# Rework of the feed-forward hidden-activation transpose path: staging buffers, where the halves are rejoined, and issue order of its copies and DMAs

A Trainium2 kernel in Tile, reviewed for correctness before it was run.

## The reference

~~~python
import math
import jax, jax.numpy as jnp
from jax import lax
import numpy as np
D_MODEL = 1024
BATCH = 1
SEQ = 256
DEPTH = 2
GRID_W = 64
NA_HEADS = 8
NA_HEAD_DIM = 64
NA_WIN_ROWS = 8
NA_WIN_COLS = 16
NA_QCOL_BLOCK = NA_WIN_COLS
NA_KCOL_BLOCK = 2 * NA_WIN_COLS
SW_HEADS = 8
SW_KV_HEADS = 2
SW_HEAD_DIM = 64
SW_WINDOW = 128
SW_BLOCK = 128
REL_BUCKETS = 32
REL_MAX_DIST = 128
D_FF = 2816
N_BRANCHES = 2
EPS = 1e-6
NEG = -1e30
NA_WIDTH = NA_HEADS * NA_HEAD_DIM
SW_Q_WIDTH = SW_HEADS * SW_HEAD_DIM
SW_KV_WIDTH = SW_KV_HEADS * SW_HEAD_DIM
IN_WIDTH = 3 * NA_WIDTH + SW_Q_WIDTH + 2 * SW_KV_WIDTH + N_BRANCHES * D_MODEL
kernel_name = "hybrid_natten_swa_macaron_encoder"
def rms_norm(x, g):
    xf = x.astype(jnp.float32)
    y = xf * lax.rsqrt(jnp.mean(xf * xf, axis=-1, keepdims=True) + EPS)
    return (y * g.astype(jnp.float32)).astype(x.dtype)
def swiglu(x, w_gate, w_up, w_down):
    return (jax.nn.silu(x @ w_gate) * (x @ w_up)) @ w_down
def t5_bucket(rel):
    nb = REL_BUCKETS // 2
    max_exact = nb // 2
    n = np.abs(rel)
    large = max_exact + (np.log(np.maximum(n, 1) / max_exact)
                         / np.log(REL_MAX_DIST / max_exact) * (nb - max_exact)).astype(np.int32)
    large = np.minimum(large, nb - 1)
    return ((rel > 0) * nb + np.where(n < max_exact, n, large)).astype(np.int32)
def neighbourhood_attention(q, k, v, rpb):
    B, S, H, dh = q.shape
    rows = S // GRID_W
    kr = min(NA_WIN_ROWS, rows)
    ncb = GRID_W // NA_QCOL_BLOCK
    r = np.arange(rows)
    row_start = np.clip(r - kr // 2, 0, rows - kr)
    key_rows = row_start[:, None] + np.arange(kr)
    cb = np.arange(ncb)
    kcol_start = np.clip(cb * NA_QCOL_BLOCK - NA_WIN_COLS // 2, 0, GRID_W - NA_KCOL_BLOCK)
    key_cols = kcol_start[:, None] + np.arange(NA_KCOL_BLOCK)
    key_idx = (key_rows[:, None, :, None] * GRID_W + key_cols[None, :, None, :])
    key_idx = key_idx.reshape(rows, ncb, kr * NA_KCOL_BLOCK)
    kg = k[:, key_idx]
    vg = v[:, key_idx]
    qb = q.reshape(B, rows, ncb, NA_QCOL_BLOCK, H, dh)
    s = jnp.einsum('brcqhd,brckhd->bhrcqk', qb, kg).astype(jnp.float32) / math.sqrt(dh)
    q_cols = cb[:, None] * NA_QCOL_BLOCK + np.arange(NA_QCOL_BLOCK)
    q_col_start = np.clip(q_cols - NA_WIN_COLS // 2, 0, GRID_W - NA_WIN_COLS)
    kc = key_cols[:, None, :]
    col_ok = (kc >= q_col_start[..., None]) & (kc < q_col_start[..., None] + NA_WIN_COLS)
    row_idx = key_rows - r[:, None] + NA_WIN_ROWS - 1
    col_idx = np.clip(kc - q_cols[..., None] + NA_WIN_COLS - 1, 0, 2 * NA_WIN_COLS - 2)
    bias = rpb[:, row_idx[:, None, None, :, None], col_idx[None, :, :, None, :]]
    bias = bias.reshape(H, rows, ncb, NA_QCOL_BLOCK, kr * NA_KCOL_BLOCK)
    mask = np.broadcast_to(col_ok[None, :, :, None, :],
                           (rows, ncb, NA_QCOL_BLOCK, kr, NA_KCOL_BLOCK))
    mask = mask.reshape(rows, ncb, NA_QCOL_BLOCK, kr * NA_KCOL_BLOCK)
    s = jnp.where(mask, s + bias.astype(jnp.float32), NEG)
    p = jax.nn.softmax(s, axis=-1)
    o = jnp.einsum('bhrcqk,brckhd->brcqhd', p.astype(v.dtype), vg)
    return o.reshape(B, S, H * dh)
def sliding_window_gqa(q, k, v, rel_bias, sink):
    B, S, _, dh = q.shape
    nb = S // SW_BLOCK
    rep = SW_HEADS // SW_KV_HEADS
    qb = q.reshape(B, nb, SW_BLOCK, SW_KV_HEADS, rep, dh)
    pad = ((0, 0), (SW_BLOCK, SW_BLOCK), (0, 0), (0, 0))
    kp = jnp.pad(k, pad).reshape(B, nb + 2, SW_BLOCK, SW_KV_HEADS, dh)
    vp = jnp.pad(v, pad).reshape(B, nb + 2, SW_BLOCK, SW_KV_HEADS, dh)
    kb = jnp.concatenate([kp[:, :-2], kp[:, 1:-1], kp[:, 2:]], axis=2)
    vb = jnp.concatenate([vp[:, :-2], vp[:, 1:-1], vp[:, 2:]], axis=2)
    s = jnp.einsum('bnqgrd,bnkgd->bgrnqk', qb, kb).astype(jnp.float32) / math.sqrt(dh)
    a = np.arange(SW_BLOCK)[:, None]
    j = np.arange(3 * SW_BLOCK)[None, :]
    rel = j - SW_BLOCK - a
    kpos = (np.arange(nb)[:, None, None] - 1) * SW_BLOCK + j[None]
    mask = (np.abs(rel)[None] <= SW_WINDOW) & (kpos >= 0) & (kpos < S)
    bias = rel_bias.astype(jnp.float32).reshape(SW_KV_HEADS, rep, 1, SW_BLOCK, 3 * SW_BLOCK)
    s = jnp.where(mask, s + bias, NEG)
    sink_b = sink.astype(jnp.float32).reshape(SW_KV_HEADS, rep, 1, 1, 1)
    m = jnp.maximum(s.max(axis=-1, keepdims=True), sink_b)
    e = jnp.exp(s - m)
    p = e / (e.sum(axis=-1, keepdims=True) + jnp.exp(sink_b - m))
    o = jnp.einsum('bgrnqk,bnkgd->bnqgrd', p.astype(v.dtype), vb)
    return o.reshape(B, S, SW_HEADS * dh)
def setup_inputs(seed: int = 0) -> dict:
    key = jax.random.key(seed)
    ks = jax.random.split(key, 24)
    L, D, F = DEPTH, D_MODEL, D_FF
    nrm = lambda k, shape, fan: jax.random.normal(k, shape, jnp.float32) * fan ** -0.5
    gain = lambda k, shape: 1.0 + 0.05 * jax.random.normal(k, shape, jnp.float32)
    return {
        "x": jax.random.normal(ks[0], (BATCH, SEQ, D), jnp.float32),
        "ffn1_norm": gain(ks[1], (L, D)),
        "ffn1_w_gate": nrm(ks[2], (L, D, F), D),
        "ffn1_w_up": nrm(ks[3], (L, D, F), D),
        "ffn1_w_down": nrm(ks[4], (L, F, D), F),
        "mix_norm": gain(ks[5], (L, D)),
        "w_in": nrm(ks[6], (L, D, IN_WIDTH), D),
        "b_gate": 0.01 * jax.random.normal(ks[7], (L, N_BRANCHES * D), jnp.float32),
        "na_q_norm": gain(ks[8], (L, NA_HEAD_DIM)),
        "na_k_norm": gain(ks[9], (L, NA_HEAD_DIM)),
        "na_rpb": 0.1 * jax.random.normal(ks[10], (L, NA_HEADS, 2 * NA_WIN_ROWS - 1, 2 * NA_WIN_COLS - 1), jnp.float32),
        "sw_q_norm": gain(ks[11], (L, SW_HEAD_DIM)),
        "sw_k_norm": gain(ks[12], (L, SW_HEAD_DIM)),
        "sw_sink": 0.5 * jax.random.normal(ks[13], (L, SW_HEADS), jnp.float32),
        "t5_rel_table": 0.1 * jax.random.normal(ks[14], (REL_BUCKETS, SW_HEADS), jnp.float32),
        "w_branch_na": nrm(ks[15], (L, NA_WIDTH, D), NA_WIDTH),
        "w_branch_sw": nrm(ks[16], (L, SW_Q_WIDTH, D), SW_Q_WIDTH),
        "w_out": nrm(ks[17], (L, D, D), D),
        "ffn2_norm": gain(ks[18], (L, D)),
        "ffn2_w_gate": nrm(ks[19], (L, D, F), D),
        "ffn2_w_up": nrm(ks[20], (L, D, F), D),
        "ffn2_w_down": nrm(ks[21], (L, F, D), F),
    }
def reference(x, ffn1_norm, ffn1_w_gate, ffn1_w_up, ffn1_w_down, mix_norm, w_in, b_gate,
              na_q_norm, na_k_norm, na_rpb, sw_q_norm, sw_k_norm, sw_sink, t5_rel_table,
              w_branch_na, w_branch_sw, w_out, ffn2_norm, ffn2_w_gate, ffn2_w_up, ffn2_w_down):
    B, S, D = x.shape
    rel = np.arange(3 * SW_BLOCK)[None, :] - SW_BLOCK - np.arange(SW_BLOCK)[:, None]
    t5_bias = jnp.transpose(t5_rel_table[t5_bucket(rel)], (2, 0, 1))
    splits = np.cumsum([NA_WIDTH, NA_WIDTH, NA_WIDTH, SW_Q_WIDTH, SW_KV_WIDTH, SW_KV_WIDTH])
    for l in range(DEPTH):
        x = x + 0.5 * swiglu(rms_norm(x, ffn1_norm[l]), ffn1_w_gate[l], ffn1_w_up[l], ffn1_w_down[l])
        h = rms_norm(x, mix_norm[l])
        z = h @ w_in[l]
        qa, ka, va, qs, ks_, vs, zg = jnp.split(z, splits, axis=-1)
        qa = rms_norm(qa.reshape(B, S, NA_HEADS, NA_HEAD_DIM), na_q_norm[l])
        ka = rms_norm(ka.reshape(B, S, NA_HEADS, NA_HEAD_DIM), na_k_norm[l])
        va = va.reshape(B, S, NA_HEADS, NA_HEAD_DIM)
        o_na = neighbourhood_attention(qa, ka, va, na_rpb[l])
        qs = rms_norm(qs.reshape(B, S, SW_HEADS, SW_HEAD_DIM), sw_q_norm[l])
        ks_ = rms_norm(ks_.reshape(B, S, SW_KV_HEADS, SW_HEAD_DIM), sw_k_norm[l])
        vs = vs.reshape(B, S, SW_KV_HEADS, SW_HEAD_DIM)
        o_sw = sliding_window_gqa(qs, ks_, vs, t5_bias, sw_sink[l])
        g = jax.nn.sigmoid((zg + b_gate[l]).astype(jnp.float32)).astype(x.dtype)
        g = g.reshape(B, S, N_BRANCHES, D)
        merged = g[:, :, 0] * (o_na @ w_branch_na[l]) + g[:, :, 1] * (o_sw @ w_branch_sw[l])
        x = x + merged @ w_out[l]
        x = x + 0.5 * swiglu(rms_norm(x, ffn2_norm[l]), ffn2_w_gate[l], ffn2_w_up[l], ffn2_w_down[l])
    return x
_drawn_inputs = setup_inputs
def setup_inputs(seed=0):
    import zlib
    import numpy as np
    out = dict(_drawn_inputs(seed))
    spreads = {}
    factors = {'mix_norm': 3.535,
     'b_gate': 8.0,
     'na_q_norm': 7.693,
     'na_k_norm': 7.227,
     'na_rpb': 4.069,
     'sw_q_norm': 8.0,
     'sw_k_norm': 8.0,
     'sw_sink': 8.0,
     't5_rel_table': 6.912}
    for name, (base, spread) in spreads.items():
        noise = np.random.default_rng([zlib.crc32(name.encode()), seed]).standard_normal(out[name].shape)
        drawn = base * np.exp(spread * noise) if base else spread * noise
        out[name] = __import__('jax').numpy.asarray(drawn.astype(out[name].dtype))
    for name, factor in factors.items():
        out[name] = (out[name] * factor).astype(out[name].dtype)
    return out
~~~

## The kernel before

This version passed the check below.

~~~python
import math
from contextlib import ExitStack
import numpy as np
import concourse.bass as bass
import concourse.tile as tile
from concourse import mybir
from concourse.masks import make_identity
from concourse._compat import with_exitstack
F32 = mybir.dt.float32
F32R = mybir.dt.float32r
I32 = mybir.dt.int32
BF16 = mybir.dt.bfloat16
U16 = mybir.dt.uint16
AF = mybir.ActivationFunctionType
ALU = mybir.AluOpType
AX = mybir.AxisListType
PSUM = bass.MemoryType.PSUM
DRAM = bass.MemoryType.DRAM
P = 128
D = 1024
S = 256
L = 2
FF = 2816
T = S // P
KD = D // P
FC = 256
NFC = FF // FC
NH = 8
DH = 64
GW = 64
ROWS = S // GW
NRC = 31
NRR = 15
HB = NRR * NRC
T2W = 5 * NRC + GW
EPS = 1e-6
NEG = -1e30
RING = 6
RAW = 4
LAG = 3
NORM_LAG, QK_LAG, P_LAG, V_LAG, M_LAG = 4.0, 16, 10, 7.5, 5.5
MORE = {"Q1": 2, ("sw", 4): 1.5, ("na", 4): 2, ("na", 5): 1.5}
ORDER = ("Q0 Q1 K0 K1 q1 q0 a5 k0 a5 k1 a3 v0 a1 a5 v1 a3 g0 a1 a5 g1 a4 g2 a0 g3 a0 a4 g4 a1 a5 g5 a4 "
         "g6 a0 g7")
FMAX = 3.0e38
IN_W = 4352
HEAD = 128
PLAN = "SFGFGGFGGSS"
PREP = {3: 1, 5: 3, 7: 6}
PREP_FIRST = {5: 1, 7: 3, 8: 6}
NS = sum(kind != "S" for kind in PLAN)
@with_exitstack
def hybrid_encoder(ctx, tc, x, w_gu1, w_d1, w_in, b_gate, qk_gain, rpb, sink, t5,
                   w_bna, w_bsw, w_out, w_gu2, w_d2, c_mask, c_band, out):
    nc = tc.nc
    const = ctx.enter_context(tc.tile_pool(name="const", bufs=1))
    ring = ctx.enter_context(tc.tile_pool(name="ring", bufs=1))
    act = ctx.enter_context(tc.tile_pool(name="act", bufs=1))
    small = ctx.enter_context(tc.tile_pool(name="small", bufs=4))
    ps_g = ctx.enter_context(tc.tile_pool(name="ps_g", bufs=2, space=PSUM))
    ps_acc = ctx.enter_context(tc.tile_pool(name="ps_acc", bufs=1, space=PSUM))
    ps_tp = ctx.enter_context(tc.tile_pool(name="ps_tp", bufs=2, space=PSUM))
    dram = ctx.enter_context(tc.tile_pool(name="dram", bufs=1, space=DRAM))
    def pad(pool, name, nbytes):
        nc.vector.memset(pool.tile([P, nbytes // 4], F32, name=name, tag=name, bufs=1), 0.0)
    wide = act.tile([P, HEAD + D], F32, name="x0", tag="x0")
    gain = wide[:, :3 * L * KD].rearrange("p (n k) -> p n k", n=3 * L)
    xs = [wide[:, HEAD:], act.tile([P, D], F32, name="x1", tag="x1")]
    def fetch(t, h):
        if (t, h) == (0, 0):
            nc.sync.dma_start(wide[:, :HEAD + 512], x[:P, :HEAD + 512])
        else:
            nc.sync.dma_start(xs[t][:, h * 512:(h + 1) * 512],
                              x[t * P:(t + 1) * P, HEAD + h * 512:HEAD + (h + 1) * 512])
    fetch(0, 0)
    ident = const.tile([P, P], F32, name="ident")
    make_identity(nc, ident)
    ident_r = const.tile([P, P], F32R, name="ident_r")
    nc.vector.tensor_copy(ident_r, ident)
    mhalf = const.tile([P, 8], F32, name="mhalf")
    nc.vector.memset(mhalf, -0.5)
    warm = const.tile([P, 1], F32, name="warm")
    warmed = nc.scalar.activation(warm, ident[:, :1], AF.Silu)
    qkg = const.tile([P, L, 4], F32, name="qkg")
    mask = const.tile([P, GW], F32, name="mask")
    snk = const.tile([P, L * NH], F32, name="snk")
    nsnk = const.tile([P, L * NH], F32, name="nsnk")
    def constants():
        with tc.issue_after(rstd_done[0].ins):
            nc.gpsimd.dma_start(qkg, qk_gain)
            nc.gpsimd.dma_start(mask, c_mask)
            nc.gpsimd.dma_start(snk, bass.AP(tensor=sink.tensor, offset=sink.offset, ap=[[0, P], [1, L * NH]]))
    def scaled():
        for g in (0, 2):
            nc.vector.scalar_tensor_tensor(qkg[:, :, g + 1], qkg[:, :, g + 1], 1.0 / math.sqrt(DH), qkg[:, :, g],
                                           op0=ALU.mult, op1=ALU.mult)
        nc.vector.tensor_scalar(nsnk, snk, -1.0, None, op0=ALU.mult)
    pad(const, "pad_c", 416)
    blank = ring.tile([P, 2, 512], F32R, name="blank", tag="wl", bufs=RING)
    nc.vector.memset(blank[:, 0, :].bitcast(F32), 0.0)
    idle = ps_acc.tile([P, 512], F32, name="idle", tag="po")
    def warmup(n):
        for _ in range(n):
            nc.tensor.matmul(idle, blank[:, 0, :P], blank[:, 0, :], start=True, stop=True)
    chain = {}
    def linked(engine, emit):
        with ExitStack() as order:
            if engine in chain:
                order.enter_context(tc.issue_after(chain[engine].ins))
            inst = emit()
        if chain:
            chain[engine] = inst
        return inst
    def parts(r, nk=2, n=512):
        wh = ring.tile([P, 2, 512], F32R, name="wh", tag="wh", bufs=RING)
        wl = ring.tile([P, 2, 512], F32R, name="wl", tag="wl", bufs=RING)
        split_to(wh[:, :nk, :n], wl[:, :nk, :n], r)
        return wh, wl
    def load(src, nk, n):
        raw = ring.tile([P, 2, 512], F32, name="raw", tag="raw", bufs=RAW)
        r = raw[:, :nk, :n]
        nc.sync.dma_start(r, src)
        return parts(r, nk, n)
    def columns(w, l, c0, n, nk=KD):
        return [load(w[l, 2 * i * P:(2 * i + 2) * P, c0:c0 + n].rearrange("(k p) n -> p k n", p=P), 2, n)
                for i in range(nk // 2)]
    def rows(w, l, k):
        return load(w[l, k * P:(k + 1) * P, :].rearrange("p (h n) -> p h n", h=2), 2, 512)
    now = [0.0]
    later = []
    def defer(lag, key, fn):
        later.append((now[0] + lag, len(later), key, fn))
        later.sort(key=lambda e: e[0])
    def need(*keys):
        for e in [e for e in later if e[2] in keys]:
            later.remove(e)
            e[3]()
    def tick(cost):
        now[0] += cost
        while later and later[0][0] <= now[0]:
            later.pop(0)[3]()
    def three(ps, xh, xl, wh, wl, first, last):
        nc.tensor.matmul(ps, xh, wh, start=first, stop=False)
        nc.tensor.matmul(ps, xh, wl, start=False, stop=False)
        nc.tensor.matmul(ps, xl, wh, start=False, stop=last)
    def rsqrt(v, n):
        y = small.tile([P, 8], F32, name="rs_y", tag="rs_y")[:, :n]
        rstd_done[0] = nc.gpsimd.tensor_tensor(y, v, mhalf[:, :n], ALU.pow)
        return y
    def flipped(ap):
        step, n = ap.ap[-1]
        return bass.AP(tensor=ap.tensor, offset=ap.offset + step * (n - 1), ap=[*ap.ap[:-1], [-step, n]])
    last_hi = [None]
    def split_to(hi, lo, src):
        last_hi[0] = linked("act", lambda: nc.scalar.activation(hi, src, AF.Copy))
        linked("dve", lambda: nc.vector.tensor_tensor(lo, src, hi.bitcast(F32), ALU.subtract))
    rstd_done = [None]
    xT = [None] * T
    rstd = [None] * T
    ssq = [None] * T
    def norm(t, n, half, apart=False):
        if half == 0:
            xT[t] = [act.tile([P, KD, P], F32R, name=f"x{p}{t}", tag=f"x{p}{t}") for p in "hl"]
            ssq[t] = small.tile([P, 2], F32, name="ssq", tag="ssq")
        ks = slice(4 * half, 4 * half + 4)
        tp = ps_tp.tile([P, 4, P], F32, name="tp", tag="tp")
        for i in range(4):
            k = 4 * half + i
            nc.tensor.transpose(tp[:, i, :], xs[t][:, k * P:(k + 1) * P], ident)
        xg = act.tile([P, 4, P], F32, name="xg", tag="xg", bufs=2)
        if apart and half == 1:
            for i in range(4):
                linked("act", lambda: nc.scalar.activation(xg[:, i, :], tp[:, i, :], AF.Copy,
                                                           scale=gain[:, n, 4 + i:5 + i]))
        else:
            linked("dve", lambda: nc.vector.tensor_tensor(
                xg, tp, gain[:, n, ks].unsqueeze(2).to_broadcast([P, 4, P]), ALU.mult))
        split_to(*(x[:, ks, :] for x in xT[t]), xg)
        if not apart:
            square(t, half)
    def square(t, half, junk=None):
        if junk is None:
            junk = act.tile([P, 512], BF16, name="junk", tag="xg", bufs=2)
        linked("act", lambda: nc.scalar.activation(junk, xs[t][:, half * 512:(half + 1) * 512], AF.Square,
                                                   accum_out=ssq[t][:, half:half + 1]))
        if half == 1:
            v = small.tile([P, 1], F32, name="ms", tag="ms")
            nc.vector.tensor_tensor(v, ssq[t][:, :1], ssq[t][:, 1:], ALU.add)
            nc.vector.tensor_scalar(v, v, 1.0 / D, EPS, op0=ALU.mult, op1=ALU.add)
            rstd[t] = rsqrt(v, 1)
    def opening(w, l, early):
        def piece(i, c=0):
            return load(w[l, 2 * i * P:(2 * i + 2) * P, c * 512:(c + 1) * 512].rearrange("(k p) n -> p k n", p=P),
                        2, 512)
        ps = [ps_g.tile([P, 512], F32, name="g", tag="g") for _ in range(T)]
        def steps(t, i):
            wh, wl = pieces[i]
            xh, xl = xT[t]
            for a, b in ((xh, wh), (xl, wh), (xh, wl)):
                for k in (2 * i, 2 * i + 1):
                    nc.tensor.matmul(ps[t], a[:, k, :], b[:, k % 2, :], start=a is xh and b is wh and k == 0,
                                     stop=b is wl and k == KD - 1)
            tick(2)
        pieces = []
        chain["act"] = warmed
        warmup(5)
        norm(0, 0, 0, True)
        pieces.append(piece(0))
        warmup(5)
        fetch(1, 0)
        norm(1, 0, 0, True)
        pieces.append(piece(1))
        fetch(0, 1)
        fetch(1, 1)
        warmup(3)
        steps(0, 0)
        norm(0, 0, 1, True)
        steps(1, 0)
        pieces.append(piece(2))
        norm(1, 0, 1, True)
        pieces.append(piece(3))
        square(0, 0, idle)
        square(0, 1, idle)
        for i in (1, 2, 3):
            for t in range(T):
                steps(t, i)
        second = [piece(0, 1)]
        square(1, 0, idle)
        early(ps[0])
        second.append(piece(1, 1))
        square(1, 1, idle)
        second += [piece(i, 1) for i in range(2, KD // 2)]
        chain.clear()
        defer(24, "constants", constants)
        defer(70, "scaled", scaled)
        return ps, second
    def project(t, pieces, n):
        ps = ps_g.tile([P, 512], F32, name="g", tag="g")
        for k in range(KD):
            need(("norm", t, k // 4))
            xh, xl = xT[t]
            wh, wl = pieces[k // 2]
            three(ps[:, :n], xh[:, k, :], xl[:, k, :], wh[:, k % 2, :n], wl[:, k % 2, :n], k == 0, k == KD - 1)
            tick(n / 512)
        return ps
    ACC = ((("pt", 1), ("po", 1)), (("sc", 2), ("sc", 2)))
    def out_bank(t, d):
        tag, n = ACC[t][d]
        return ps_acc.tile([P, 512], F32, name="acc", tag=tag, bufs=n)
    def out_rows(get, acc, k0, k1, last, w, l, scale, after, rest=None, split=None):
        pieces = [(k, *rows(w, l, k)) for k in range(k0, k1)]
        if split:
            split()
        for t in range(T):
            for d in range(2):
                for k, wh, wl in pieces:
                    first = acc[t][d] is None
                    if first:
                        acc[t][d] = out_bank(t, d)
                    xh, xl = get(t, k)
                    three(acc[t][d], xh, xl, wh[:, d, :], wl[:, d, :], first, last and k == k1 - 1)
                    tick(1)
                if last:
                    xd = xs[t][:, d * 512:(d + 1) * 512]
                    updated = nc.vector.scalar_tensor_tensor(xd, acc[t][d], scale, xd, op0=ALU.mult, op1=ALU.add)
                    if rest and t + d == 0:
                        with tc.issue_after(updated.ins):
                            rest()
                    after(t, d)
    def ffn(l, n, w_gu, w_d, after):
        with tc.tile_pool(name="ffn", bufs=1) as fp:
            hs = {}
            SLOT = ((1, 2), (0, 3))
            on_way = []
            def send(c, hh):
                z = act.tile([P, 2, 4 * P], U16, name="z16", tag="xg", bufs=2)
                nc.scalar.activation(z, hh.bitcast(U16).rearrange("p s (n two) -> p two (s n)", two=2), AF.Copy)
                zT = fp.tile([P, 2 * 4, P], U16, name="zT", tag="zT")
                nc.sync.dma_start_transpose(zT, z.rearrange("p two n -> p (two n)"))
                on_way.append((c, zT))
            def arrive():
                c, zT = on_way.pop(0)
                m = 4 if PLAN[c] == "S" else 7
                hi = fp.tile([P, m, P], F32R, name=f"hi{m}", tag=f"hi{m}", bufs=NS if m == 7 else NFC - NS)
                lo = fp.tile([P, m, P], F32R, name=f"lo{m}", tag=f"lo{m}", bufs=NS if m == 7 else NFC - NS)
                a = fp.tile([P, 8, P], F32, name="a", tag="sums", bufs=2)
                with tc.issue_after(last_hi[0].ins):
                    nc.scalar.activation(a[:, :4, :].bitcast(U16).rearrange("p s (n two) -> p two (s n)", two=2),
                                         zT.rearrange("p (two s) n -> p two (s n)", two=2), AF.Copy)
                if m == 7:
                    for to, x, y, op in ((4, 0, 3, ALU.add), (6, 1, 0, ALU.subtract), (5, 4, 1, ALU.subtract),
                                         (7, 2, 5, ALU.subtract)):
                        nc.vector.tensor_tensor(a[:, to, :], a[:, x, :], a[:, y, :], op)
                    split_to(hi, lo, a[:, 1:, :])
                else:
                    split_to(hi, lo, a[:, :4, :])
                hs[c] = (hi, lo)
            def get(t, k):
                return [h[:, SLOT[t][k % 2], :] for h in hs[k // 2]]
            stored = {}
            def block_row(k, c0=0, n=2):
                r = ring.tile([P, 2, 512], F32, name="raw", tag="raw", bufs=RAW)[:, :n, :]
                nc.sync.dma_start(r, w_d[l, k * P:(k + 1) * P, :n * 512].rearrange("p (h n) -> p h n", h=n))
                return r
            def differences(r0, r1, into):
                sub = lambda to, x, y: nc.vector.tensor_tensor(to, x, y, ALU.subtract)
                u = fp.tile([P, 2, 512], F32, name="u", tag="sums", bufs=2)
                sub(u[:, 0, :], r1[:, 1, :], r0[:, 1, :])
                sub(u[:, 1, :], r0[:, 1, :], r0[:, 0, :])
                us = into("u", u)
                v = fp.tile([P, 2, 512], F32, name="v", tag="sums", bufs=2)
                sub(v[:, 0, :], r1[:, 1, :], u[:, 1, :])
                sub(v[:, 1, :], r1[:, 0, :], v[:, 0, :])
                return us, into("v", v)
            def prepare(c):
                def into(name, r):
                    hl = [fp.tile([P, 2, 512], F32R, name=f"{name}{p}{c}", tag=f"{name}{p}{c}") for p in "hl"]
                    split_to(*hl, r)
                    return hl
                stored[c] = differences(block_row(2 * c), block_row(2 * c + 1), into)
            def sevens(c):
                r0 = block_row(2 * c, n=1 if c in stored else 2)
                r1 = block_row(2 * c + 1)
                place = ("xh0", "xl0", "xh1", "xl1")[(c - PLAN[:c].count("S")) % 4]
                both = act.tile([P, 2, 512], F32R, name="corner", tag=place)
                corner = [both[:, i, :] for i in range(2)]
                split_to(*corner, r0[:, 0, :])
                low = parts(r1)
                us, vs = stored.get(c) or differences(r0, r1, lambda name, r: parts(r))
                if on_way and c >= 2:
                    arrive()
                half = lambda pair, i: [p[:, i, :] for p in pair]
                return (("1", 0, corner), ("2", 1, half(low, 0)), ("3", 6, half(low, 1)), ("5", 3, half(us, 1)),
                        ("6", 4, half(vs, 0)), ("4", 2, half(vs, 1)), ("7", 5, half(us, 0)))
            def down():
                acc = [[None] * 2 for _ in range(T)]
                banks = {"2": (0, 0), "3": (0, 1), "4": (1, 0)}
                extra, rest = {}, []
                c = 0
                while c < NFC:
                    if PLAN[c] == "S":
                        end = NFC if "S" * (NFC - c) == PLAN[c:] else c + 1
                        out_rows(get, acc, 2 * c, 2 * end, end == NFC, w_d, l, 0.5, after, *rest,
                                 split=None if c else arrive)
                        c = end
                        continue
                    final = c == max(PLAN.rindex("F"), PLAN.rindex("G"))
                    for name, slot, (wh, wl) in sevens(c):
                        if name in banks:
                            t, d = banks[name]
                            first = acc[t][d] is None
                            if first:
                                acc[t][d] = out_bank(t, d)
                            bank = acc[t][d]
                        else:
                            first = name not in extra
                            if first:
                                pool, tag = (ps_g, "g") if name in "16" else (ps_tp, "tp")
                                extra[name] = pool.tile([P, 512], F32, name=tag, tag=tag)
                            bank = extra[name]
                        three(bank, *[h[:, slot, :] for h in hs[c]], wh, wl, first, final and name in extra)
                        tick(1)
                    if final:
                        rest.append(combine(extra))
                    c += 1
            def combine(acc):
                p1, p16 = [fp.tile([P, 2, 512], F32, name=n, tag="sums", bufs=2) for n in ("p1", "p16")]
                ends = act.tile([P, 512], F32, name="ends", tag="xg", bufs=2)
                nc.scalar.activation(p1[:, 0, :], acc["1"], AF.Copy, scale=0.5)
                def plus(to, name, x):
                    nc.vector.scalar_tensor_tensor(to, acc[name], 0.5, x, op0=ALU.mult, op1=ALU.add)
                    return to
                def add(t, d, u):
                    xd = xs[t][:, d * 512:(d + 1) * 512]
                    nc.vector.tensor_tensor(xd, xd, u, ALU.add)
                plus(xs[0][:, :512], "1", xs[0][:, :512])
                u2 = plus(p1[:, 1, :], "6", p1[:, 0, :])
                u3 = plus(p16[:, 0, :], "7", u2)
                u4 = plus(p16[:, 1, :], "5", u2)
                add(0, 1, u4)
                def rest():
                    plus(ends, "5", u3)
                    add(1, 0, u3)
                    add(1, 1, ends)
                return rest
            def glu(t, ps, pair):
                if t == 0:
                    pair[0] = act.tile([P, 4, P], F32, name="hh", tag="xg", bufs=2)
                h = pair[0][:, 0::3, :] if t else pair[0][:, 1:3, :]
                gate, up = (ps[:, i * FC:(i + 1) * FC].rearrange("p (i n) -> p i n", i=2) for i in range(2))
                linked("act", lambda: nc.scalar.activation(h, gate, AF.Silu, scale=rstd[t]))
                linked("dve", lambda: nc.vector.scalar_tensor_tensor(h, up, rstd[t], h, op0=ALU.mult, op1=ALU.mult))
            for c in range(NFC):
                first = n == 0 and c == 0
                pair = [None]
                if first:
                    both, second = opening(w_gu, l, lambda ps: glu(0, ps, pair))
                elif n == 0 and c == 1:
                    pieces = second
                else:
                    pieces = columns(w_gu, l, c * 512, 512)
                if c >= 2:
                    arrive()
                prep = PREP if n else PREP_FIRST
                if c in prep:
                    prepare(prep[c])
                for t in range(T):
                    if not first:
                        glu(t, project(t, pieces, 512), pair)
                    elif t:
                        glu(t, both[t], pair)
                send(c, pair[0])
            down()
    vec_d = dram.tile([NH, 511], F32, name="vec_d")
    def relative():
        vec = act.tile([P, 512], F32, name="vec", tag="xg", bufs=2)[:NH, :511]
        table = small.tile([NH, 32], F32, name="table", tag="table", bufs=1)
        with tc.issue_after(rstd_done[0].ins):
            nc.gpsimd.dma_start(vec, c_band)
            nc.gpsimd.dma_start(table, t5)
        for a, n, b, step in _runs(_t5_constants()[0]):
            src = table[:, b:b + 1].to_broadcast([NH, n]) if step == 0 else table[:, min(b, b + step * (n - 1)):][:, :n]
            if step < 0:
                src = flipped(src)
            nc.gpsimd.tensor_tensor(vec[:, a:a + n], vec[:, a:a + n], src, ALU.add)
        nc.gpsimd.dma_start(vec_d, vec)
    def mix(l, n, after):
        with tc.tile_pool(name="mix", bufs=1) as mp:
            def normed(ps, t, nh, dst):
                w = nh * DH
                z = mp.tile([P, 512], F32, name="z", tag="z", bufs=3)[:, :w]
                nc.scalar.activation(z, ps[:, :w], AF.Copy, scale=rstd[t])
                sq = act.tile([P, 512], F32, name="sq", tag="xg", bufs=2)[:, :w]
                nc.scalar.activation(sq, z, AF.Square)
                v = small.tile([P, 8], F32, name="hv", tag="hv")[:, :nh]
                nc.vector.tensor_reduce(v, sq.rearrange("p (h d) -> p h d", h=nh), AX.X, ALU.add)
                nc.vector.tensor_scalar(v, v, 1.0 / DH, EPS, op0=ALU.mult, op1=ALU.add)
                r = rsqrt(v, nh)
                nc.vector.tensor_tensor(dst, z.rearrange("p (h d) -> p h d", h=nh),
                                        r.unsqueeze(2).to_broadcast([P, nh, DH]), ALU.mult)
            def queries(key, ps, t, qT):
                qn = act.tile([P, NH, DH], F32, name="qn", tag="xg", bufs=2)
                normed(ps, t, NH, qn)
                qs = mp.tile([P, NH, 2, DH], F32R, name="qs", tag="qk", bufs=2)
                split_to(qs[:, :, 0, :], qs[:, :, 1, :], qn)
                def turn():
                    for half in range(2):
                        tp = ps_tp.tile([P, 4, P], F32R, name="tp", tag="tp")
                        for j in range(4):
                            nc.tensor.transpose(tp[:, j, :], qs[:, 4 * half + j].rearrange("p two d -> p (two d)"),
                                                ident_r)
                        nc.scalar.activation(qT[:, 4 * half:4 * half + 4, t * P:(t + 1) * P], flipped(tp), AF.Copy)
                defer(QK_LAG + MORE.get(key, 0), key, turn)
            def keys(key, ps, t, nh, g, kh, kl):
                kn = mp.tile([P, NH, 2, DH], F32, name="kn", tag="qk", bufs=2)
                normed(ps, t, nh, kn[:, :nh, 0, :])
                nc.gpsimd.tensor_copy(kn[:, :nh, 1, :], kn[:, :nh, 0, :])
                gk = qkg[:, l, g:g + 1]
                def turn():
                    for h0 in range(0, nh, 4):
                        m = min(4, nh - h0)
                        tp = ps_tp.tile([P, 4, P], F32, name="tp", tag="tp")
                        for j in range(m):
                            nc.tensor.transpose(tp[:, j, :], kn[:, h0 + j].rearrange("p two d -> p (two d)"), ident)
                        hi = kh[:, h0:h0 + m, t * P:(t + 1) * P]
                        nc.scalar.activation(hi, tp[:, :m, :], AF.Copy, scale=gk)
                        nc.vector.scalar_tensor_tensor(kl[:, h0:h0 + m, t * P:(t + 1) * P], tp[:, :m, :], gk,
                                                       hi.bitcast(F32), op0=ALU.mult, op1=ALU.subtract)
                defer(QK_LAG, key, turn)
            def values(hi, lo, ps, t):
                nc.scalar.activation(hi, ps, AF.Copy, scale=rstd[t])
                nc.vector.scalar_tensor_tensor(lo, ps, rstd[t], hi.bitcast(F32), op0=ALU.mult, op1=ALU.subtract)
            def attend(name, ins, qT, kh, kl, kidx, bias_of, vcol, ready, oT, sink_l=None):
                oh, ol = oT
                po = [None, None]
                with tc.issue_after(rstd_done[0].ins):
                    bias = [bias_of(0), bias_of(1)]
                def urgent(fn):
                    def run(*args):
                        with tc.high_priority(500):
                            fn(*args)
                    return run
                @urgent
                def front(h):
                    need(*ins)
                    if h + 2 < NH:
                        bias.append(bias_of(h + 2))
                    b = bias.pop(0)
                    least = FMAX
                    if sink_l is not None:
                        sk, least = (v[:, sink_l * NH + h:sink_l * NH + h + 1] for v in (snk, nsnk))
                    ps = ps_acc.tile([P, T, S], F32, name="sc", tag="sc", bufs=2)
                    S_ = mp.tile([P, T, S], F32, name="S", tag="S", bufs=LAG)
                    mx = small.tile([P, T], F32, name="mx", tag="mx")
                    sm = small.tile([P, T], F32, name="sm", tag="sm")
                    for t in range(T):
                        for i, k in enumerate((kh, kl)):
                            nc.tensor.matmul(ps[:, t, :], qT[:, h, t * P:(t + 1) * P], k[:, kidx(h), :],
                                             start=i == 0, stop=i == 1)
                    for t in range(T):
                        nc.vector.tensor_tensor_reduce(S_[:, t, :], ps[:, t, :], b(t), -1.0, least,
                                                       ALU.add, ALU.min, mx[:, t:t + 1])
                    for t in range(T):
                        nc.scalar.activation(S_[:, t, :], S_[:, t, :], AF.Exp, bias=mx[:, t:t + 1], scale=-1.0,
                                             accum_out=sm[:, t:t + 1])
                    if sink_l is not None:
                        es = small.tile([P, T], F32, name="es", tag="es")
                        nc.scalar.activation(es, mx, AF.Exp, bias=sk)
                        nc.vector.tensor_tensor(sm, sm, es, ALU.add)
                    nc.vector.reciprocal(sm, sm)
                    nc.gpsimd.tensor_tensor(S_, S_, sm.unsqueeze(2).to_broadcast([P, T, S]), ALU.mult)
                    defer(P_LAG + MORE.get((name, h), 0), (name, h, 0), lambda: turn(h, S_))
                @urgent
                def turn(h, S_):
                    tp = ps_acc.tile([P, T, T, P], F32, name="pt", tag="pt")
                    for t in range(T):
                        for kt in range(T):
                            nc.tensor.transpose(tp[:, kt, t, :], S_[:, t, kt * P:(kt + 1) * P], ident)
                    ph = mp.tile([P, T, T, P], F32R, name="ph", tag="ph", bufs=2)
                    pl = mp.tile([P, T, T, P], F32R, name="pl", tag="pl", bufs=2)
                    split_to(ph, pl, tp)
                    defer(V_LAG, (name, h, 1), lambda: back(h, ph, pl))
                @urgent
                def back(h, ph, pl):
                    assert ready()
                    if h % 2 == 0:
                        po[0] = ps_acc.tile([P, 2, T, P], F32, name="po", tag="po")
                        po[1] = mp.tile([P, T, P], F32, name="o", tag="o", bufs=2)
                    for kt in range(T):
                        for i, p in enumerate((ph, pl)):
                            nc.tensor.matmul(po[0][:, h % 2], vcol(kt, h), p[:, kt], start=kt + i == 0,
                                             stop=kt + i == 2)
                    a, b = (0, DH) if h % 2 == 0 else (DH, 0)
                    o, ov = po[1], flipped(po[0][:, h % 2])
                    nc.scalar.activation(o[a:a + DH], ov[b:b + DH], AF.Copy)
                    nc.vector.tensor_tensor(o[a:a + DH], o[a:a + DH], ov[a:a + DH], ALU.add)
                    if h % 2:
                        split_to(oh[:, h // 2], ol[:, h // 2], o)
                for h in range(NH):
                    yield lambda h=h: front(h)
            def pair(name, tag, shape):
                both = mp.tile([P, 2, *shape], F32R, name=name, tag=tag)
                return both[:, 0], both[:, 1]
            sqT = mp.tile([P, NH, S], F32R, name="sqT", tag="sq")
            skT = pair("skT", "sk", [2, S])
            sv = mp.tile([P, T, 2, 3 * DH], F32R, name="sv")
            qT = mp.tile([P, NH, S], F32R, name="qT")
            kT = (mp.tile([P, NH, S], F32R, name="kh", tag="kh"), mp.tile([P, NH, S], F32R, name="kl"))
            va = mp.tile([P, T, NH, P], F32R, name="va")
            oB = pair("oB", "oB", [4, T, P])
            oA = pair("oA", "sq", [4, T, P])
            gate = [mp.tile([P, T, 2, 512], F32, name=f"gate{br}") for br in range(2)]
            chunk = {}
            def unit(c0, n, t):
                if c0 not in chunk:
                    chunk[c0] = columns(w_in, l, c0, n)
                return project(t, chunk[c0], n)
            def sw_kv(t):
                ps = unit(2048, 256, t)
                keys(f"K{t}", ps, t, 2, 3, *skT)
                v = ps[:, P:2 * P].rearrange("p (h d) -> p h d", h=2)
                values(sv[:, t, :, :DH], sv[:, t, :, DH:2 * DH], v, t)
                nc.gpsimd.tensor_copy(sv[:, t, :, 2 * DH:], sv[:, t, :, :DH])
            def na_v(t):
                v = unit(1024, 512, t).rearrange("p (j e d) -> p j e d", j=4, e=2)
                w = va[:, t].rearrange("p (j e) (c d) -> p j e c d", e=2, c=2)
                for e in range(2):
                    values(w[:, :, e, e, :], w[:, :, e, 1 - e, :], v[:, :, e, :], t)
            def gates(t, c):
                bb = mp.tile([P, 512], F32, name="bb", tag="bb")
                nc.sync.dma_start(bb, bass.AP(tensor=b_gate.tensor, offset=b_gate.offset + (l * 4 + c) * 512,
                                              ap=[[0, P], [1, 512]]))
                g = gate[c // 2][:, t, c % 2, :]
                nc.vector.scalar_tensor_tensor(g, unit(2304 + c * 512, 512, t), rstd[t], bb, op0=ALU.mult, op1=ALU.add)
                nc.scalar.activation(g, g, AF.Tanh, scale=0.5)
            def sw_bias(h):
                b = mp.tile([P, 384], F32, name="t5b", tag="t5b", bufs=2)
                nc.sync.dma_start(b, bass.AP(tensor=vec_d.tensor, offset=vec_d.offset + h * 511, ap=[[1, P], [1, 384]]))
                return lambda t: b[:, P - t * P:P - t * P + S]
            def na_bias(h):
                t2 = mp.tile([P, T2W], F32, name="t2", tag="t2", bufs=2)
                for r in range(2):
                    nc.sync.dma_start(
                        t2[r * GW:(r + 1) * GW],
                        bass.AP(tensor=rpb.tensor,
                                offset=rpb.offset + (l * NH + h) * HB + (4 + r) * NRC + 15 - (GW - 1),
                                ap=[[1, GW], [1, T2W]]))
                b = mp.tile([P, T, ROWS, GW], F32, name="b", tag="b", bufs=2)
                base = t2[:, :]
                src = bass.AP(tensor=base.tensor, offset=base.offset + 2 * NRC,
                              ap=[base.ap[0], [-2 * NRC, T], [NRC, ROWS], [1, GW]])
                nc.gpsimd.tensor_tensor(b, src, mask[:, None, None, :].to_broadcast([P, T, ROWS, GW]), ALU.add)
                return lambda t: b[:, t].rearrange("p r c -> p (r c)")
            sw = attend("sw", ("Q0", "Q1", "K0", "K1"), sqT, *skT, lambda h: h // 4, sw_bias,
                        lambda kt, h: sv[:, kt, h // 4, h % 2 * DH:h % 2 * DH + P], lambda: True, oB, sink_l=l)
            na = attend("na", ("q0", "q1", "k0", "k1"), qT, *kT, lambda h: h, na_bias,
                        lambda kt, h: va[:, kt, h, :], lambda: "v1" in done, oA)
            step = {
                "Q": lambda t: queries(f"Q{t}", unit(1536, 512, t), t, sqT),
                "K": sw_kv,
                "q": lambda t: queries(f"q{t}", unit(0, 512, t), t, qT),
                "k": lambda t: keys(f"k{t}", unit(512, 512, t), t, NH, 1, *kT),
                "v": na_v,
                "g": lambda i: gates(i % 2, i // 2),
            }
            done = set()
            heads = iter([*[(sw, h) for h in range(NH)], *[(na, h) for h in range(NH)]])
            due = 0
            for token in ORDER.split():
                if token[0] == "a":
                    it, h = next(heads)
                    due = max(due, now[0] + int(token[1:]))
                    defer(due - now[0], ("front", it is na, h), next(it))
                else:
                    step[token[0]](int(token[1:]))
                    done.add(token)
            need(*[("front", True, h) for h in range(NH)])
            def branch(br, acc, t, pieces, ks):
                oh, ol = (oA, oB)[br]
                for k in ks:
                    wh, wl = pieces[k // 2]
                    for stage in range(2):
                        need((("na", "sw")[br], 2 * k, stage), (("na", "sw")[br], 2 * k + 1, stage))
                    three(acc, oh[:, k, t, :], ol[:, k, t, :], wh[:, k % 2, :], wl[:, k % 2, :], k == 0, k == 3)
                    tick(1)
            def gated(br, acc, t, d):
                g = gate[br][:, t, d, :]
                nc.vector.scalar_tensor_tensor(g, g, 1.0, acc, op0=ALU.add, op1=ALU.mult)
            def local(d):
                pieces = columns(w_bsw, l, d * 512, 512, 4)
                for t in range(T):
                    acc = ps_g.tile([P, 512], F32, name="g", tag="g")
                    branch(1, acc, t, pieces, range(4))
                    gated(1, acc, t, d)
            mT = [[act.tile([P, KD, P], F32R, name=f"x{p}{t}", tag=f"x{p}{t}") for p in "hl"] for t in range(T)]
            def merge(t, d):
                tp = ps_tp.tile([P, 4, P], F32, name="tp", tag="tp")
                for j in range(4):
                    nc.tensor.transpose(tp[:, j, :], gate[0][:, t, d, j * P:(j + 1) * P], ident)
                split_to(*(m[:, 4 * d:4 * d + 4, :] for m in mT[t]), tp)
            def grid(d):
                pieces = columns(w_bna, l, d * 512, 512, 4)
                acc = [ps_acc.tile([P, 512], F32, name="br", tag="sc", bufs=2) for _ in range(T)]
                for ks in ((0, 1, 2), (3,)):
                    for t in range(T):
                        branch(0, acc[t], t, pieces, ks)
                for t in range(T):
                    gated(0, acc[t], t, d)
                    g = gate[0][:, t, d, :]
                    nc.vector.tensor_tensor(g, g, gate[1][:, t, d, :], ALU.add)
                    defer(M_LAG, ("merge", t, d), lambda t=t: merge(t, d))
            for d in range(2):
                local(d)
                grid(d)
            def get(t, k):
                need(("merge", t, k // 4))
                return [m[:, k, :] for m in mT[t]]
            acc = [[None] * 2 for _ in range(T)]
            for k in (0, 4):
                out_rows(get, acc, k, k + 4, k == 4, w_out, l, 0.5, after)
    def store(t, d):
        cols = slice(d * 512, (d + 1) * 512)
        nc.sync.dma_start(out[t * P:(t + 1) * P, cols], xs[t][:, cols])
    def soon(n):
        return lambda t, d: defer(NORM_LAG - ((n, t, d) == (3, 1, 0)), ("norm", t, d), lambda: norm(t, n, d))
    defer(180, "relative", relative)
    for l in range(L):
        ffn(l, 3 * l, w_gu1, w_d1, soon(3 * l + 1))
        mix(l, 3 * l + 1, soon(3 * l + 2))
        ffn(l, 3 * l + 2, w_gu2, w_d2, soon(3 * l + 3) if l + 1 < L else store)
def _t5_constants():
    rel = np.arange(-255, 256)
    nb, exact = 16, 8
    n = np.abs(rel)
    large = exact + (np.log(np.maximum(n, 1) / exact) / np.log(128 / exact) * (nb - exact)).astype(np.int32)
    bucket = (rel > 0) * nb + np.where(n < exact, n, np.minimum(large, nb - 1))
    band = np.where(n <= 128, 0.0, NEG).astype(np.float32)
    return [int(b) for b in bucket], np.ascontiguousarray(np.broadcast_to(band, (NH, 511)))
def _runs(bucket):
    runs, a = [], 0
    while a < len(bucket):
        step = bucket[a + 1] - bucket[a] if a + 1 < len(bucket) else 0
        step = step if abs(step) == 1 and a + 2 < len(bucket) and bucket[a + 2] - bucket[a + 1] == step else 0
        n = 1
        while a + n < len(bucket) and bucket[a + n] - bucket[a + n - 1] == step:
            n += 1
        runs.append((a, n, bucket[a], step))
        a += n
    return runs
def _window_constant():
    q = np.arange(GW)[:, None]
    k = np.arange(GW)[None, :]
    start = np.clip(q - 8, 0, GW - 16)
    m = np.where((k >= start) & (k < start + 16), 0.0, NEG).astype(np.float32)
    return np.ascontiguousarray(np.concatenate([m, m], 0)[::-1])
def kernel(**inputs):
    import concourse.bacc as _bacc
    from concourse.bass_utils import run_bass_kernel_spmd as _run
    a = {k: np.ascontiguousarray(v) for k, v in inputs.items()}
    def gate_up(g, u):
        return np.ascontiguousarray(
            np.stack([g.reshape(L, D, NFC, FC), u.reshape(L, D, NFC, FC)], axis=3)).reshape(L, D, 2 * FF)
    norms = np.stack([a["ffn1_norm"], a["mix_norm"], a["ffn2_norm"]], axis=1).reshape(3 * L, KD, P)
    qk = np.stack([a["na_q_norm"], a["na_k_norm"], a["sw_q_norm"], a["sw_k_norm"]], axis=2)
    band = _t5_constants()[1]
    x_in = np.zeros((S, HEAD + D), np.float32)
    x_in[:, HEAD:] = a["x"].reshape(S, D)
    x_in[:P, :3 * L * KD] = norms.transpose(2, 0, 1).reshape(P, 3 * L * KD)
    arrays = {
        "x": x_in,
        "w_gu1": gate_up(a["ffn1_w_gate"], a["ffn1_w_up"]),
        "w_d1": a["ffn1_w_down"],
        "w_in": a["w_in"],
        "b_gate": a["b_gate"],
        "qk_gain": np.ascontiguousarray(np.concatenate([qk, qk], axis=1).transpose(1, 0, 2)),
        "rpb": a["na_rpb"],
        "sink": a["sw_sink"],
        "t5": np.ascontiguousarray(a["t5_rel_table"].T),
        "w_bna": a["w_branch_na"],
        "w_bsw": a["w_branch_sw"],
        "w_out": a["w_out"],
        "w_gu2": gate_up(a["ffn2_w_gate"], a["ffn2_w_up"]),
        "w_d2": a["ffn2_w_down"],
        "c_mask": _window_constant(),
        "c_band": band,
    }
    nc = _bacc.Bacc("TRN2", target_bir_lowering=False, num_devices=1, dynamic_dma_scratch_size=2048)
    feeds, args = {}, []
    for name, v in arrays.items():
        feeds[f"in_{name}"] = v
        args.append(nc.dram_tensor(f"in_{name}", v.shape, mybir.dt.from_np(v.dtype), kind="ExternalInput").ap())
    args.append(nc.dram_tensor("out_0", (S, D), F32, kind="ExternalOutput").ap())
    with tile.TileContext(nc, schedule_with_timeline_sim=True) as tc:
        with tc.manual_schedule(engines={mybir.EngineType.PE}):
            hybrid_encoder(tc, *args)
    r = _run(nc, [feeds], core_ids=[0])
    return r.results[0]["out_0"].reshape(1, S, D)
~~~

## The change

The 16-bit staging tiles of each chunk's hidden activations move out of the shared `xg` and `zT` buffers into the `lo`/`hi` slots that the same chunk fills later, so no separate staging space is needed. The rejoin into fp32 moves from `arrive` to `send`, leaving `arrive` only the sums and the hi/lo split. Two explicit ordering edges keep queues from blocking: the rejoin of chunk c-1 issues after the pack copy of chunk c, and the transpose DMA of chunk c-3 issues after the second weight load of chunk c.

~~~diff
--- before.py
+++ after.py
@@ -115,16 +115,20 @@
         wh = ring.tile([P, 2, 512], F32R, name="wh", tag="wh", bufs=RING)
         wl = ring.tile([P, 2, 512], F32R, name="wl", tag="wl", bufs=RING)
         split_to(wh[:, :nk, :n], wl[:, :nk, :n], r)
         return wh, wl
+    last_load = [None]
     def load(src, nk, n):
         raw = ring.tile([P, 2, 512], F32, name="raw", tag="raw", bufs=RAW)
         r = raw[:, :nk, :n]
-        nc.sync.dma_start(r, src)
+        last_load[0] = nc.sync.dma_start(r, src)
         return parts(r, nk, n)
-    def columns(w, l, c0, n, nk=KD):
+    def behind(inst, other):
+        tc.add_manual_dep(inst.ins, other.ins.name,
+                          mybir.DependencyInfo(mybir.DependencyClass.NoSync, mybir.DependencyReason.DATA))
+    def columns(w, l, c0, n, ks=range(KD // 2)):
         return [load(w[l, 2 * i * P:(2 * i + 2) * P, c0:c0 + n].rearrange("(k p) n -> p k n", p=P), 2, n)
-                for i in range(nk // 2)]
+                for i in ks]
     def rows(w, l, k):
         return load(w[l, k * P:(k + 1) * P, :].rearrange("p (h n) -> p h n", h=2), 2, 512)
     now = [0.0]
     later = []
@@ -149,11 +153,10 @@
         return y
     def flipped(ap):
         step, n = ap.ap[-1]
         return bass.AP(tensor=ap.tensor, offset=ap.offset + step * (n - 1), ap=[*ap.ap[:-1], [-step, n]])
-    last_hi = [None]
     def split_to(hi, lo, src):
-        last_hi[0] = linked("act", lambda: nc.scalar.activation(hi, src, AF.Copy))
+        linked("act", lambda: nc.scalar.activation(hi, src, AF.Copy))
         linked("dve", lambda: nc.vector.tensor_tensor(lo, src, hi.bitcast(F32), ALU.subtract))
     rstd_done = [None]
     xT = [None] * T
     rstd = [None] * T
@@ -270,25 +273,29 @@
     def ffn(l, n, w_gu, w_d, after):
         with tc.tile_pool(name="ffn", bufs=1) as fp:
             hs = {}
             SLOT = ((1, 2), (0, 3))
-            on_way = []
+            on_way, sent, joined = [], {}, {}
+            def half(c, p, shape=None, dtype=F32R):
+                m, n = (4, NFC - NS) if PLAN[c] == "S" else (7, NS)
+                return fp.tile(shape or [P, m, P], dtype, name=p if shape else f"{p}{m}", tag=f"{p[:2]}{m}", bufs=n)
             def send(c, hh):
-                z = act.tile([P, 2, 4 * P], U16, name="z16", tag="xg", bufs=2)
-                nc.scalar.activation(z, hh.bitcast(U16).rearrange("p s (n two) -> p two (s n)", two=2), AF.Copy)
-                zT = fp.tile([P, 2 * 4, P], U16, name="zT", tag="zT")
-                nc.sync.dma_start_transpose(zT, z.rearrange("p two n -> p (two n)"))
-                on_way.append((c, zT))
+                m = 8 if PLAN[c] == "S" else 14
+                z = half(c, "lo16", [P, m, P], U16)[:, :8, :].rearrange("p s n -> p (s n)")
+                taken = nc.scalar.activation(z.rearrange("p (two n) -> p two n", two=2),
+                                             hh.bitcast(U16).rearrange("p s (n two) -> p two (s n)", two=2), AF.Copy)
+                zT = half(c, "hi16", [P, m, P], U16)[:, :8, :]
+                sent[c] = nc.sync.dma_start_transpose(zT, z)
+                if c - 1 in joined:
+                    behind(joined[c - 1], taken)
+                a = fp.tile([P, 8, P], F32, name="a", tag="sums", bufs=2)
+                joined[c] = nc.scalar.activation(a[:, :4, :].bitcast(U16).rearrange("p s (n two) -> p two (s n)", two=2),
+                                                 zT.rearrange("p (two s) n -> p two (s n)", two=2), AF.Copy)
+                on_way.append((c, a))
             def arrive():
-                c, zT = on_way.pop(0)
-                m = 4 if PLAN[c] == "S" else 7
-                hi = fp.tile([P, m, P], F32R, name=f"hi{m}", tag=f"hi{m}", bufs=NS if m == 7 else NFC - NS)
-                lo = fp.tile([P, m, P], F32R, name=f"lo{m}", tag=f"lo{m}", bufs=NS if m == 7 else NFC - NS)
-                a = fp.tile([P, 8, P], F32, name="a", tag="sums", bufs=2)
-                with tc.issue_after(last_hi[0].ins):
-                    nc.scalar.activation(a[:, :4, :].bitcast(U16).rearrange("p s (n two) -> p two (s n)", two=2),
-                                         zT.rearrange("p (two s) n -> p two (s n)", two=2), AF.Copy)
-                if m == 7:
+                c, a = on_way.pop(0)
+                hi, lo = half(c, "hi"), half(c, "lo")
+                if PLAN[c] != "S":
                     for to, x, y, op in ((4, 0, 3, ALU.add), (6, 1, 0, ALU.subtract), (5, 4, 1, ALU.subtract),
                                          (7, 2, 5, ALU.subtract)):
                         nc.vector.tensor_tensor(a[:, to, :], a[:, x, :], a[:, y, :], op)
                     split_to(hi, lo, a[:, 1:, :])
@@ -397,9 +404,13 @@
                     both, second = opening(w_gu, l, lambda ps: glu(0, ps, pair))
                 elif n == 0 and c == 1:
                     pieces = second
                 else:
-                    pieces = columns(w_gu, l, c * 512, 512)
+                    pieces = []
+                    for i in range(KD // 2):
+                        pieces += columns(w_gu, l, c * 512, 512, [i])
+                        if i == 1 and c - 3 in sent:
+                            behind(sent[c - 3], last_load[0])
                 if c >= 2:
                     arrive()
                 prep = PREP if n else PREP_FIRST
                 if c in prep:
@@ -626,9 +637,9 @@
             def gated(br, acc, t, d):
                 g = gate[br][:, t, d, :]
                 nc.vector.scalar_tensor_tensor(g, g, 1.0, acc, op0=ALU.add, op1=ALU.mult)
             def local(d):
-                pieces = columns(w_bsw, l, d * 512, 512, 4)
+                pieces = columns(w_bsw, l, d * 512, 512, range(2))
                 for t in range(T):
                     acc = ps_g.tile([P, 512], F32, name="g", tag="g")
                     branch(1, acc, t, pieces, range(4))
                     gated(1, acc, t, d)
@@ -638,9 +649,9 @@
                 for j in range(4):
                     nc.tensor.transpose(tp[:, j, :], gate[0][:, t, d, j * P:(j + 1) * P], ident)
                 split_to(*(m[:, 4 * d:4 * d + 4, :] for m in mT[t]), tp)
             def grid(d):
-                pieces = columns(w_bna, l, d * 512, 512, 4)
+                pieces = columns(w_bna, l, d * 512, 512, range(2))
                 acc = [ps_acc.tile([P, 512], F32, name="br", tag="sc", bufs=2) for _ in range(T)]
                 for ks in ((0, 1, 2), (3,)):
                     for t in range(T):
                         branch(0, acc[t], t, pieces, ks)
~~~

## The check

The check is the build for the chip, then a run in the instruction-level simulator with its race detector on. The run must end, and the outputs must be finite and agree with the reference within bounds. The ways it can end:

A. it passes
B. a data race: two accesses to the same memory (SBUF, PSUM or DRAM) that nothing orders, a PSUM bank conflict among them
C. a semaphore race: a wait that different increments can meet, or an increment or clear that is not ordered with a wait and can change what the wait sees
D. deadlock or hang: instructions wait on each other for ever, whether the build finds the cycle, the simulator stops, or the run times out
E. NaN or inf turns up in an output or on the way
F. wrong values: finite, but they differ from the reference by more than the check allows
G. a read of memory that was never written or still holds another tile's data, or an access out of bounds
H. the build refuses the kernel: no space, an operand or instruction that the hardware rules do not allow, or a check of the builder such as low-precision accumulation
I. the chip stops the program with an error

## The review, before the run

**Layouts and dtypes.** `z` is the first 8x128 U16 of a `lo` slot, and `zT` is the same extent of a `hi` slot. Slot sizes match: 8·128·2 = 4·128·4 = 2048 B, and 14·128·2 = 7·128·4 = 3584 B. The rearranges give the same element order as before. The transpose keeps 2-byte data, 128 partitions, an aligned SBUF destination and the sync queue, which is what the Trainium skill's page "DMA: Bandwidth & Descriptors" asks for. Safe.

**Names.** `sevens` has its own local `half`, while `arrive` closes over the new one. `columns(..., range(2))` replaces `nk=4`, which gave two pieces. Safe.

**`hi`/`lo` slot counts.** The plan has 8 non-S and 3 S chunks. At `send(8)`, six `hi7` tiles (chunks 1 to 6) are final and two `hi16` are in flight, so 8 of 8. Each later `hi` reuses a slot that its own `hi16` has released. `hi4` peaks at 3 of 3. Safe with slots taken from a free pool.

**Ordering edges.** `behind(joined[c - 1], taken)` and `behind(sent[c - 3], last_load[0])` both point forward, so an earlier instruction waits for a later one. On its own, load (c,1) needs only the `raw` slot and, through the 6-deep `wh` ring, `project(c-3)`. That makes no cycle unless another holder of `raw` stands in between.

**`sums`, bufs=2 (least trusted).** `a` used to be written and consumed inside `arrive`. Now `a(c)` is allocated in `send(c)` and lives until `arrive` two trips later. `differences` also needs two slots at once, because the first write of `v` reads `u`: `sub(v[:, 0, :], r1[:, 1, :], u[:, 1, :])`. At `prepare` in trip c, `a(c-1)` is outstanding. So `u` must follow the first write of `a(c-1)`, and `v` must wait for its release in the next trip's `arrive`. Until `u` is written, the two `block_row` tiles hold 2 of the 4 `raw` slots, and `r1` keeps its slot until `v` is written.

**One `prepare` with a gap of two trips.** `PREP = {3: 1, 5: 3, 7: 6}` survives. For trip 3, `a(2)` needs `sent[2]`, which waits for load (5,1). Loads (4,0) to (5,1) pass through the two remaining `raw` slots, helped by `project(3)`. The next `prepare` loads come after load (5,1).

**The first FFN uses `PREP_FIRST = {5: 1, 7: 3, 8: 6}`.** Trips 7 and 8 are adjacent.
- `sums` order is a(6), u(3), v(3), a(7), u(6), v(6).
- `raw` order is (7,0..3), r0, r1 for chunk 3, (8,0..3), r0', r1' for chunk 6, (9,0), (9,1).
- u(3) cannot be first written before a(6), whose first write is `joined[6]`.
- `joined[6]` reads the output of `sent[6]`.
- At c=9, `sent[6]` is put behind load (9,1).
- Load (9,1) follows load (9,0), and load (9,0) needs a `raw` slot. All four are held by r0, r1, r0', r1'.
- r0 is freed only after u(3) reads it. r0' and r1' wait for u(6) and v(6), which come after v(3) and a(7) in `sums`.

The cycle is `joined[6]` → `sent[6]` → load (9,1) → load (9,0) → release of r0 → u(3) → first write of a(6), which is `joined[6]`. Reordering DVE, ACT or PE work cannot break it, because every link is a slot, a data dependence or the new edge. The old version had no in-flight `a` and no edge on `sent`, so adjacent `prepare` calls were harmless.

**Down phase.** `sevens(2)` calls `differences` before `arrive(10)`, with a(10) in flight. There `v` waits for `arrive(10)`, which depends on nothing from `v`, so it resolves.

**Races and numerics.** Staging reuse goes through tracked tiles, so the accesses are ordered by the framework. The arithmetic is unchanged.

The remaining doubt is whether first writes within a tag are strictly held to code order. If u(3) could pass a(6), the build would get through.

A 0.16, B 0.02, C 0.01, D 0.74, E 0.01, F 0.02, G 0.01, H 0.03, I 0.00.

Forecast: D

## The result

The version deadlocked.

~~~text
DeadlockException: Deadlock detected!
Tile raw_1062 (needed by I-1063, InstDMACopy from kernel.py::123) is waiting for a slot of tag 'raw' (without tag= or offset=, a tile's tag is its name) of pool 'ring' (bufs=4); all of that tag's slots are held by raw_872, raw_874, raw_983, raw_985.
If the tiles on a line above must be live at the same time, raise bufs= for their tag or give some of them another tag.
  line 744, in kernel: with tile.TileContext(nc, schedule_with_timeline_sim=True) as tc:
~~~

## The repair

A later version passed the same check. Against the failing version:

~~~diff
--- before.py
+++ after.py
@@ -274,7 +274,7 @@
         with tc.tile_pool(name="ffn", bufs=1) as fp:
             hs = {}
             SLOT = ((1, 2), (0, 3))
-            on_way, sent, joined = [], {}, {}
+            on_way, sent, apart = [], {}, {}
             def half(c, p, shape=None, dtype=F32R):
                 m, n = (4, NFC - NS) if PLAN[c] == "S" else (7, NS)
                 return fp.tile(shape or [P, m, P], dtype, name=p if shape else f"{p}{m}", tag=f"{p[:2]}{m}", bufs=n)
@@ -285,14 +285,15 @@
                                              hh.bitcast(U16).rearrange("p s (n two) -> p two (s n)", two=2), AF.Copy)
                 zT = half(c, "hi16", [P, m, P], U16)[:, :8, :]
                 sent[c] = nc.sync.dma_start_transpose(zT, z)
-                if c - 1 in joined:
-                    behind(joined[c - 1], taken)
+                apart[c] = taken
+                on_way.append((c, zT))
+            def arrive():
+                c, zT = on_way.pop(0)
                 a = fp.tile([P, 8, P], F32, name="a", tag="sums", bufs=2)
-                joined[c] = nc.scalar.activation(a[:, :4, :].bitcast(U16).rearrange("p s (n two) -> p two (s n)", two=2),
-                                                 zT.rearrange("p (two s) n -> p two (s n)", two=2), AF.Copy)
-                on_way.append((c, a))
-            def arrive():
-                c, a = on_way.pop(0)
+                joined = nc.scalar.activation(a[:, :4, :].bitcast(U16).rearrange("p s (n two) -> p two (s n)", two=2),
+                                              zT.rearrange("p (two s) n -> p two (s n)", two=2), AF.Copy)
+                if c + 1 < NFC:
+                    behind(joined, apart[c + 1])
                 hi, lo = half(c, "hi"), half(c, "lo")
                 if PLAN[c] != "S":
                     for to, x, y, op in ((4, 0, 3, ALU.add), (6, 1, 0, ALU.subtract), (5, 4, 1, ALU.subtract),
~~~

## Why

**Where the message sits.** `raw_1062` is needed by I-1063, so tiles and instructions appear to share one number counter. That lets the numbers be counted against the code.

- `raw_872` and `raw_874`, like `raw_983` and `raw_985`, are two apart. This fits `differences(block_row(2 * c), block_row(2 * c + 1), into)`, where only one DMA lies between the two tiles. In `load`, two tiles and the two splitting instructions follow each DMA.
- `prepare` takes 18 numbers: 4 for the two rows, 7 each for `u` and `v`. Two `project` calls and two `glu` calls take 55, `send` 6, four loads 24, and `arrive` of a seven-product chunk 8. The sum is 111, which is 983 − 872.
- From 983, 18 + 55 + 6 = 79 gives 1062, the first load of the next trip.

Two `prepare` calls one trip apart exist only in `PREP_FIRST = {5: 1, 7: 3, 8: 6}`, at trips 7 and 8. In code order the holders therefore come first: rows of chunk 3 (trip 7), then rows of chunk 6 (trip 8). The waiter, load (9,0), is last.

**The cycle.** The failing `send` creates `a` in tag `sums` (bufs=2) and writes it there:
`joined[c] = nc.scalar.activation(a[:, :4, :]...`.

The order of first writes in `sums` is a(6), u(3), v(3), a(7), u(6), v(6).

1. Load (9,0) waits for one of the four `raw` slots.
2. Of the chunk 3 rows, r0 is released only after u(3) has read it, and r1 only after v(3), which comes later, has read it. The chunk 6 rows wait for u(6) and v(6), which are later still in `sums`.
3. u(3) may not be first written before a(6), whose first write is the rejoin of chunk 6.
4. That rejoin reads the output of `sent[6]`.
5. At c = 9, `behind(sent[c - 3], last_load[0])` puts `sent[6]` behind load (9,1).
6. Load (9,1) follows load (9,0) in tag `raw`.

**The repair.** It moves the `a` tile and the rejoin back into `arrive`; `on_way` carries `zT` instead. The order becomes a(5), u(3), v(3), a(6), u(6), v(6).

Now u(3) depends on `sent[5]`, which waits for load (8,1). The chunk 3 rows hold two `raw` slots, and loads (8,0) and (8,1) use the other two. So r0 of chunk 3 can be released before load (9,0) needs a slot. v(3), and with it r1, needs a(5) to be released in `arrive` of chunk 5. There hi(5) comes after hi16(6) in tag `hi7`, and the first write of hi16(6) is `sent[6]`, so by the same rule r1 can stay held until load (9,1).

For chunk 6, u(6) waits through a(6) for load (9,1), and the slot that r0 of chunk 3 gave up is free even if r1 and the two chunk 6 rows hold the other three; loads (9,0) and (9,1) can use it in turn. This is a cure: u(3) no longer waits for a load of trip 9.

**Lines with no part in it.**
- The dictionary `apart`, which holds the pack copies where `joined` held the rejoins, goes with the move. The edge `behind(joined, apart[c + 1])` keeps the same relation, the rejoin of c after the pack copy of c+1. The guard `c + 1 < NFC` only avoids a missing entry for the last chunk.
- The `lo16`/`hi16` staging slots and the `columns` signature stay in the passing version.

The edge on `sent` also stays. It is a link of the cycle but harmless without the early `a`. Dropping the edge instead should break the cycle too (not run).

**Not settled.** The tool prints only the `raw` end; the `sums` and `sent` links come from the code and the rule on first writes.

## On a chip

Nothing would reach a chip, because the build stops in slot allocation at the exit of `tile.TileContext` and yields no program. This rests on the tool message and the code; no run shows what a chip would do.

## The review in hindsight

The review was right, in letter and in mechanism. The deciding step was to write out the two tag orders side by side: "`sums` order is a(6), u(3), v(3), a(7), u(6), v(6)" and the `raw` order up to "(9,0), (9,1)". It then looked for a pair of trips in which the rows of one `prepare` could not be released before the next. That singled out trips 7 and 8 of `PREP_FIRST`. The number count in the message agrees with its prediction in full: four block-row tiles hold `raw`, and the first load of trip 9 waits.

Its closing doubt, whether first writes within a tag keep code order, was already answered by the slot rule: tiles of one tag are first written in the order in which the code writes them. The statement that `PREP` survives in trip 3 is reasoned but was not tested by this build, which stopped in the first feed-forward block. The same schedule is built in the passing version, but with `a` in its new place.

## What to carry to other kernels

When the first write of a tile moves to an earlier place in the loop, write out the new order of first writes of its whole tag. Every later tile of that tag now also waits for whatever the moved tile's first write waits for. When the same change adds an edge that makes an earlier instruction wait for a later load, follow that load's slot back to its holders, and do so for the trips in which the irregular work comes closest together.
